# A change to a kernel

A Trainium2 kernel in raw Bass. Each change is traced through the code before it is run; then its result is given, and at the end why.

## The inputs

From the reference program:

~~~python
D_MODEL = 2048
BATCH = 1
SEQ = 512
DEPTH = 1
DEC_BATCH = 1
DEC_SEQ = 256
PAST_LEN = 128
ATTN_HEADS = 16
ATTN_HEAD_DIM = 128
ATTN_WIDTH = ATTN_HEADS * ATTN_HEAD_DIM
DILATED_PATTERNS = ((128, 1), (512, 4), (2048, 16))
N_BUCKETS = 32
BUCKET_MAX_DIST = 1024
SSM_HEADS = 32
SSM_HEAD_DIM = 64
SSM_WIDTH = SSM_HEADS * SSM_HEAD_DIM
SSM_GROUPS = 4
SSM_HEADS_PER_GROUP = SSM_HEADS // SSM_GROUPS
SSM_STATE = 128
CONV_WIDTH = 5
CHUNK = 128
CONV_CH = SSM_WIDTH + 2 * SSM_GROUPS * SSM_STATE
MIX_WIDTH = ATTN_WIDTH + SSM_WIDTH
IN_COLS = 4 * ATTN_WIDTH + SSM_WIDTH + CONV_CH + 2 * SSM_HEADS
EPS = 1e-6
kernel_name = "hybrid_dilated_attn_ssd_encoder"
_drawn_inputs = setup_inputs
def setup_inputs(seed: int = 0) -> dict:
    key = jax.random.key(seed)
    ks = jax.random.split(key, 16)
    f32 = jnp.float32
    dt0 = jnp.exp(jax.random.uniform(ks[8], (DEPTH, SSM_HEADS), f32) * (math.log(0.1) - math.log(0.001))
                  + math.log(0.001))
    dt1 = jnp.exp(jax.random.uniform(ks[9], (DEPTH, SSM_HEADS), f32) * (math.log(0.1) - math.log(0.001))
                  + math.log(0.001))
    return {
        "x_prompt": jax.random.normal(ks[0], (BATCH, SEQ, D_MODEL), f32),
        "x_sample": jax.random.normal(ks[1], (DEC_BATCH, DEC_SEQ, D_MODEL), f32),
        "pre_norm_g": 1.0 + 0.1 * jax.random.normal(ks[2], (DEPTH, D_MODEL), f32),
        "w_in": jax.random.normal(ks[3], (DEPTH, D_MODEL, IN_COLS), f32) * D_MODEL ** -0.5,
        "rel_bias_table": 0.5 * jax.random.normal(ks[4], (N_BUCKETS, ATTN_HEADS), f32),
        "attn_norm_g": 1.0 + 0.1 * jax.random.normal(ks[5], (DEPTH, ATTN_WIDTH), f32),
        "conv_w": jax.random.normal(ks[6], (DEPTH, CONV_WIDTH, CONV_CH), f32) * CONV_WIDTH ** -0.5,
        "conv_b": 0.02 * jax.random.normal(ks[7], (DEPTH, CONV_CH), f32),
        "dt_bias_fwd": dt0 + jnp.log(-jnp.expm1(-dt0)),
        "dt_bias_bwd": dt1 + jnp.log(-jnp.expm1(-dt1)),
        "a_log_fwd": jnp.log(jax.random.uniform(ks[10], (DEPTH, SSM_HEADS), f32, 1.0, 16.0)),
        "a_log_bwd": jnp.log(jax.random.uniform(ks[11], (DEPTH, SSM_HEADS), f32, 1.0, 16.0)),
        "d_skip": 1.0 + 0.1 * jax.random.normal(ks[12], (DEPTH, SSM_HEADS), f32),
        "ssm_norm_g": 1.0 + 0.1 * jax.random.normal(ks[13], (DEPTH, SSM_WIDTH), f32),
        "w_out": jax.random.normal(ks[14], (DEPTH, MIX_WIDTH, D_MODEL), f32) * MIX_WIDTH ** -0.5,
        "post_norm_g": 1.0 + 0.1 * jax.random.normal(ks[15], (DEPTH, D_MODEL), f32),
    }
def setup_inputs(seed=0):
    import zlib
    import numpy as np
    out = dict(_drawn_inputs(seed))
    spreads = {}
    factors = {'conv_b': 2.956}
    for name, (base, spread) in spreads.items():
        noise = np.random.default_rng([zlib.crc32(name.encode()), seed]).standard_normal(out[name].shape)
        drawn = base * np.exp(spread * noise) if base else spread * noise
        out[name] = __import__('jax').numpy.asarray(drawn.astype(out[name].dtype))
    for name, factor in factors.items():
        out[name] = (out[name] * factor).astype(out[name].dtype)
    return out
~~~

## The kernel

This version passes the check below. Parts that the changes do not touch are left out, as marked.

~~~python
import math
from contextlib import ExitStack
import numpy as np
import concourse.bass as bass
from concourse import mybir
P = 128
D_MODEL = 2048
SEQ, DEC_SEQ = 512, 256
T = SEQ + DEC_SEQ
HEADS, HEAD_DIM = 16, 128
WINDOWS = ((128, 1), (512, 4), (2048, 16))
N_BUCKETS, BUCKET_MAX_DIST = 32, 1024
SSM_HEADS, SSM_GROUPS = 32, 4
Q_SCALE = HEAD_DIM ** -0.5
# ... lines 15 to 17 left out
KT = D_MODEL // P
TT = T // P
PCH = SEQ // P
HALF_T = T // 2
KC = 4
NCH = KT // KC
# ... lines 24 to 37 stand in the diff
NC = CONV_TILES * NCH
HK = KT // 2
# ... lines 40 to 44 left out
STRIP = SEQ + 3 * P
BROW = 1024
# ... lines 47 to 54 left out
PAIRS = sum(r[3] for r in RUNS)
GRP = 4
STEPS = 32 // GRP
STEP_GROUPS = (4, 5, 6, 7, 0, 1, 2, 3)
# ... lines 59 to 81 left out
def encoder(nc, x_prompt, x_sample, pre_g, w_in, rel_table, attn_g, conv_w, conv_b, dtb_f, dtb_b,
# ... lines 83 to 86 left out
    ds = bass.ds
    ctx = ExitStack()
    with ctx:
# ... lines 90 to 96 left out
        def sem(name):
            return ctx.enter_context(nc.semaphore(name))
# ... lines 99 to 106 left out
        q_hi, q_lo, k_hi, k_lo = (sb(n, [P, T], f32r) for n in ("q_hi", "q_lo", "k_hi", "k_lo"))
# ... lines 108 to 121 left out
        coef_cur, loc_cur, dt_cur = cur[:, 8:36], cur[:, 36:60], cur[:, 60:84]
# ... lines 123 to 140 left out
        XW = T + 8
        xs_raw = carve(XW)
        vT, v_tok, za, xsT, zs = (carve(T) for _ in range(5))
        strip = carve(STRIP)
# ... lines 145 to 149 left out
        decay = carve(4 * T)
        er = carve(2 * T)
        cb = carve(PAIRS * P + 2 * T)
# ... lines 153 to 157 left out
        oT = stage[:, probs_at + 2 * T:probs_at + 3 * T]
# ... lines 159 to 200 left out
        ps = ctx.enter_context(nc.psum_tensor("ps", [P, 8, 512], f32))
        x_in = [sem(f"x_in{t}") for t in range(TT)]
        skip_in = sem("skip_in")
        small_in, hot_in, brow_out = sem("small_in"), sem("hot_in"), sem("brow_out")
        strip_out = sem("strip_out")
# ... lines 206 to 217 left out
            "wsum_done", "half_done", "snap_done", "comb_done", "c21_done"))
# ... lines 219 to 225 stand in the diff
        bc_conved, bc_silu, pcb_ready, pcb_read, cb_stored = (sem(n) for n in (
# ... lines 227 to 232 left out
        strip_in, decay_in, er_in, cb_in = sem("strip_in"), sem("decay_in"), sem("er_in"), sem("cb_in")
        scores_ready, sscores_ready, pt_ready, pts_ready, pv_ready, vt_ready = (sem(n) for n in (
# ... lines 235 to 237 left out
        o_out, o_sq, att_gated, ua_stored, vt_out = (sem(n) for n in (
            "o_out", "o_sq", "att_gated", "ua_stored", "vt_out"))
        conved, xs_silu, xt_ready, xt_out, xsc_done, decay_arg, decay_exp, wmat_done = (sem(n) for n in (
            "conved", "xs_silu", "xt_ready", "xt_out", "xsc_done", "decay_arg", "decay_exp", "wmat_done"))
        off_ready, off_read, diag_ready, y_gated, ys_stored = (sem(n) for n in (
            "off_ready", "off_read", "diag_ready", "y_gated", "ys_stored"))
        dve_seq = sem("dve_seq")
# ... lines 245 to 255 left out
        w_rows = w_in[0].rearrange("(k p) n -> p k n", p=P)
        w2_rows = w_out[0].rearrange("(k p) n -> p k n", p=P)
        win_chunk = lambda m: PRO_CHUNKS + m
        half_of = lambda p, n: NC + HP * p + n
        chunk_of = lambda i, m: NC + HTOT + IT_CHUNKS * i + m
        tile_of = lambda i, j: CONV_TILES + TILES * i + j
        parity_of = lambda ip, j: (1 + TILES * ip + j) % 2
# ... lines 263 to 269 left out
        def _(sp):
# ... lines 271 to 283 left out
            def load_w(n, col, c, width=P, waited=False):
                src = w_rows[:, c * KC:(c + 1) * KC, ds(col, width)]
                if not waited and (not isinstance(n, int) or n >= NCH):
                    sp.wait_ge(w_lo_done, n - NCH + 1)
                sp.dma_start(w_raw[:, c, :].rearrange("p (k n) -> p k n", k=KC)[:, :, 0:width], src
                             ).then_inc(w_in_s[c], 16)
# ... lines 290 to 299 left out
            sp.dma_start(brow_scr, brow).then_inc(brow_out, 16)
# ... lines 301 to 309 left out
            with sp.Fori(1, SSM_GROUPS) as g:
                gcol = sp.snap(g * P)
                for j, base in enumerate((COL_B, COL_C)):
                    for c in range(NCH):
# ... lines 314 to 324 stand in the diff
            def store_c1(p):
                dst = zx_scr[ds(p * (2 * P) + WIN * P, P), :]
# ... lines 327 to 431 left out
        def _(pe):
# ... lines 433 to 556 left out
            QK_PASSES = ((q_hi, k_hi), (q_hi, k_lo), (q_lo, k_hi))
            def slot(s, a, i):
# ... lines 559 to 564 stand in the diff
                                                    start=(n == 0), stop=(n == 2))
                        last.then_inc(scores_ready, 1)
                if a is not None and s == 1:
                    pe.wait_ge(biased, 6 * a + 1)
                    for t in range(2):
                        for n, (q, k) in enumerate(QK_PASSES):
                            last = nc.tensor.matmul(ps[:, 4, t * DEC_SEQ:(t + 1) * DEC_SEQ],
# ... lines 572 to 578 stand in the diff
                        for t in range(PCH):
# ... lines 580 to 586 stand in the diff
                        for t in range(2):
                            o = b * DEC_SEQ
                            last = nc.tensor.transpose(
# ... lines 590 to 596 stand in the diff
                        last = nc.tensor.matmul(ps[:, 5, :], v_tok[:, b * P:(b + 1) * P],
# ... lines 598 to 600 left out
                    for b in range(2):
                        last = nc.tensor.matmul(ps[:, 6, 0:DEC_SEQ], v_tok[:, SEQ + b * P:SEQ + (b + 1) * P],
# ... lines 603 to 609 stand in the diff
                            c = 3 * half + q
# ... lines 611 to 620 stand in the diff
                                continue
                            b, o = (bp, lc) if lc < PCH else (bs, lc - PCH)
                            for q in range(n):
                                pr = pair0 + q
                                last = nc.tensor.matmul(ps[:, b, o * P:(o + 1) * P], xsc[:, pr * P:(pr + 1) * P],
# ... lines 626 to 632 stand in the diff
                        b, o = (5, c) if c < PCH else (6, c - PCH)
                        for h in range(2):
                            last = nc.tensor.matmul(
                                ps[64 * h:64 * h + 64, b, o * P:(o + 1) * P],
                                x_tok[:, c * P + 64 * h:c * P + 64 * h + 64],
# ... lines 638 to 650 stand in the diff
                                                       vT[:, c * P:(c + 1) * P], ident)
                        last.then_inc(vt_ready, 1)
            for s in range(2 * WIN):
                j, half = divmod(s, 2)
# ... lines 655 to 681 left out
            def pair(p, pp):
                first = isinstance(p, int) and p == 0
                if not (isinstance(p, int) and p < 2):
                    pe.wait_ge(c21_done, p - 1)
                block_product(p, pp, 0, 0, y11, True)
                if first:
                    pe.wait_ge(t_lo_done, 1)
                    pe.wait_ge(tile_out, CONV_TILES)
                block_product(p, pp, 1, 2, t1, True)
                pe.wait_ge(snap_done, 3 * p + 1)
                if first:
                    pe.wait_ge(t_lo_done, 3)
                block_product(p, pp, 2, 0, t2, False)
                block_product(p, pp, 3, 1, y21, True)
                pe.wait_ge(snap_done, 3 * p + 3)
                block_product(p, pp, 4, 0, t3, False)
                block_product(p, pp, 5, 2, y22, False)
                pe.wait_ge(comb_done, 3 * p + 2)
                if first:
                    pe.wait_ge(t_lo_done, 4)
                block_product(p, pp, 6, 0, t4, False)
# ... lines 703 to 707 left out
            def iteration(i, ip, a):
                for s in range(IT_CHUNKS):
                    j, c = divmod(s, NCH)
                    if a is None and s == 0:
                        pe.wait_ge(comb_done, 3 * NP)
                        pe.wait_ge(y12_back, 2)
                    if a is None and s == NCH:
                        pe.wait_ge(c21_done, NP)
# ... lines 716 to 725 stand in the diff
                        last = nc.tensor.matmul(
                            ps[:, bank, :], m[par][:, k * T + t * P:k * T + (t + 1) * P],
# ... lines 728 to 741 left out
            def out_pair(pair):
                for par in range(2):
# ... lines 744 to 753 left out
                    for nb in range(NB):
                        unit = pair * (2 * NB) + (par * NB + nb)
                        if not (isinstance(unit, int) and unit == 0):
# ... lines 757 to 771 stand in the diff
            part(0, 0, 5, 5)
            out_pair(0)
            with pe.Fori(1, STEPS // 2 - 1) as pair:
                out_pair(pair)
            out_pair(STEPS // 2 - 1)
        @block.scalar
        def _(act):
# ... lines 779 to 793 left out
            def tile_ready(tile):
                act.wait_ge(tile_done, tile + 1)
            def tile_into(tile, parity, dst, func=ACT.Copy, scale=1.0):
                nc.scalar.activation(dst.rearrange("p (b t) -> p b t", b=2),
                                     ps[:, 2 * parity:2 * parity + 2, 0:HALF_T], func, scale=scale
                                     ).then_inc(tile_out, 1)
            def tile_hi(parity, dst, scale):
                nc.scalar.activation(dst[:, :].rearrange("p (b t) -> p b t", b=2),
                                     ps[:, 2 * parity:2 * parity + 2, 0:HALF_T], ACT.Copy, scale=scale
                                     ).then_inc(qk_hi_done, 1)
# ... lines 804 to 864 left out
            def rows_and_coefs():
# ... lines 866 to 872 left out
                act.dma_start(er_scr, er_rows).then_inc(rows_stored, 16)
                act.wait_ge(cum_ready, 3)
                nc.scalar.activation(coef[:, :], ps[:, 7, 0:PAIRS * 32], ACT.Exp).then_inc(coef_exp, 1)
            for s in range(2):
                for m in (2 * s + 4, 2 * s + 5):
                    split_hi(m, m % NCH, m // NCH)
                if s == 1:
# ... lines 880 to 885 left out
                    nc.scalar.activation(cur[0:1, 120:121], cur[0:1, 114:115], ACT.Copy).then_inc(tile_out, 1)
            act.wait_ge(h_lo_done, 2 * KT)
# ... lines 888 to 893 stand in the diff
# ... lines 894 to 897 left out
            def silu_of_gates(a):
                for dst, came in ((za, za_in), (zs, zs_in)):
# ... lines 900 to 931 stand in the diff
                    for t in range(PCH):
                        nc.scalar.activation(probs[:, t * SEQ:(t + 1) * SEQ], probs[:, t * SEQ:(t + 1) * SEQ], ACT.Exp,
                                             bias=nmx[:, t:t + 1], accum_out=lsum[:, t:t + 1]).then_inc(probs_exp, 1)
                if a is not None and s == 1:
# ... lines 936 to 938 left out
                    for t in range(2):
                        nc.scalar.activation(probs_s[:, t * DEC_SEQ:(t + 1) * DEC_SEQ],
# ... lines 941 to 965 stand in the diff
                    nc.scalar.activation(oT[:, SEQ:T], ps[:, 6, 0:DEC_SEQ], ACT.Copy).then_inc(o_out, 1)
# ... lines 967 to 1003 stand in the diff
            for s in range(2 * WIN):
                for m in (2 * s + 4, 2 * s + 5):
                    if m < WIN * NCH:
# ... lines 1007 to 1011 left out
                if s % 2:
# ... lines 1013 to 1017 left out
                    act.wait_ge(tile_out, PRO_TILES + w + 1)
                    act.dma_start(zx_scr[w * P:(w + 1) * P, :], win_buf[w % 2]).then_inc(win_out[w % 2], 16)
# ... lines 1020 to 1046 left out
            def pair(p, pp):
                first = isinstance(p, int) and p == 0
                for n in range(HP):
                    half_hi(p, pp, n)
                    if n == 2 and not first:
                        c21_of(p - 1, 1 - pp)
                    if n == 4:
                        if not first:
                            act.wait_ge(c1_out, 16 * p)
                        snapshot(p, pp, 0, 2, c1_buf[:, 0:HALF_T])
                    if n == 6:
                        if not first:
                            act.wait_ge(c2_out, 16 * p)
                        else:
                            act.wait_ge(win_out[1], 16 * (WIN // 2))
                        snapshot(p, pp, 2, 4, c2_buf[:, HALF_T:T])
                    if n == 8:
# ... lines 1064 to 1077 stand in the diff
                act.wait_ge(w_in_s[m], 16 * CONV_TILES + 16)
# ... lines 1079 to 1088 left out
            def iteration(i, ip, a, final=False):
                for s in range(IT_CHUNKS):
                    m = s + NCH
# ... lines 1092 to 1098 stand in the diff
                iteration(i, i % 2, i - 1, final=(i == HEADS - 1))
# ... lines 1100 to 1107 left out
            def m_split_first(k):
                act.wait_ge(u_first_in[k], 16)
                kt = STEP_GROUPS[0] * GRP + k
                nc.scalar.activation(m_hi[0][:, k * T:(k + 1) * T], u_first[k], ACT.Copy,
                                     scale=mix_cols[:, kt:kt + 1]).then_inc(m_hi_done, 1)
# ... lines 1113 to 1116 left out
            act.wait_ge(tile_done, CONV_TILES + TILES * HEADS)
            w2_split(0)
            for s in range(IT_CHUNKS):
# ... lines 1120 to 1129 stand in the diff
                    act.wait_ge(u_in, 16 * s)
# ... lines 1131 to 1133 left out
                nc.scalar.activation(m_hi[s % 2][:, k * T:(k + 1) * T], u_raw[:, k * T:(k + 1) * T], ACT.Copy,
                                     scale=mix_cols[:, kt:kt + 1]).then_inc(m_hi_done, 1)
# ... lines 1136 to 1160 left out
        def _(dve):
# ... lines 1162 to 1165 left out
            def settle():
                dve.wait_ge(dve_seq, seq[0] + seq[1])
# ... lines 1168 to 1211 left out
            def convolve(dst, src, tap, bias, done):
                W = T + 4
# ... lines 1214 to 1250 left out
            def tt(out, a, b, op):
                did(nc.vector.tensor_tensor(out, a, b, op))
# ... lines 1253 to 1332 left out
            def columns_of_heads(a):
                did(copy(coef_cur.rearrange("p (r h) -> p r h", h=2),
                         coef[:, :].rearrange("p (r h) -> p r h", h=32)[:, :, ds(a * 2, 2)]))
                for dst, src in ((loc_cur, loc_cols), (dt_cur, dt_cols)):
                    for d in range(2):
                        did(copy(dst[:, 12 * d:12 * d + 12].rearrange("p (h c) -> p c h", h=2),
                                 src[:, :].rearrange("p (c n) -> p c n", c=TT)[:, :, ds(a * 2 + 32 * d, 2)]))
# ... lines 1340 to 1358 stand in the diff
                    tt(part, part, own.unsqueeze(1).broadcast_to([P, 2, T]), ALU.mult)
                settle()
                nc.vector.tensor_tensor(decay[:, 0:2 * T], decay[:, 0:2 * T], decay[:, 2 * T:4 * T], ALU.add
                                        ).then_inc(wmat_done, 1)
            def tile_lo(n, parity, lo, hi, scale):
                dve.wait_ge(qk_hi_done, n + 1)
                nc.vector.scalar_tensor_tensor(
                    lo[:, :].rearrange("p (b t) -> p b t", b=2), ps[:, 2 * parity:2 * parity + 2, 0:HALF_T], scale,
# ... lines 1367 to 1375 stand in the diff
                if s == 0 and i is None:
                    dve.wait_ge(scores_ready, PCH * a + PCH)
                    dve.wait_ge(strip_in, 16 * a + 16)
                if s == 0 and i is not None:
                    columns_of_channels(a)
                    dve.wait_ge(scores_ready, PCH * a + PCH)
# ... lines 1382 to 1387 stand in the diff
                            out=probs[:, t * SEQ:(t + 1) * SEQ], in0=ps[:, 4 + t, :], in1=strip[:, o:o + SEQ],
                            scale=1.0, scalar=-3e38, op0=ALU.add, op1=ALU.max,
# ... lines 1390 to 1397 stand in the diff
                    did(nc.vector.reciprocal(rinv[:, 0:4], lsum[:, 0:4]))
                    for t in range(2):
                        o = SEQ - P - t * P
                        nc.vector.tensor_tensor_reduce(
                            out=probs_s[:, t * DEC_SEQ:(t + 1) * DEC_SEQ],
                            in0=ps[:, 4, t * DEC_SEQ:(t + 1) * DEC_SEQ], in1=strip[:, o:o + DEC_SEQ],
                            scale=1.0, scalar=-3e38, op0=ALU.add, op1=ALU.max,
# ... lines 1405 to 1411 left out
                if s == 2:
                    dve.wait_ge(probs_exp, 6 * a + 6)
                    did(nc.vector.reciprocal(rinv[:, 4:6], lsum[:, 4:6]))
                    settle()
                    for t in range(2):
# ... lines 1417 to 1437 stand in the diff
                        ins = nc.vector.tensor_tensor(
                            xsc[:, pair0 * P:(pair0 + n) * P].rearrange("p (r n) -> p r n", n=64),
                            x_tok[:, sc0 * P:(sc0 + n) * P].rearrange("p (r n) -> p r n", n=64),
# ... lines 1441 to 1451 stand in the diff
                    for d, bp, bs, p0, p1, q0 in ((0, 5, 6, P, SEQ, P), (1, 7, 4, 0, SEQ - P, 0)):
                        dve.wait_ge(off_ready, 2 * a + d + 1)
                        tt(ytmp[:, p0:p1], ps[:, bp, p0:p1], er[:, d * T + p0:d * T + p1], ALU.mult)
                        nc.vector.tensor_tensor(ytmp[:, SEQ + q0:SEQ + q0 + P], ps[:, bs, q0:q0 + P],
                                                er[:, d * T + SEQ + q0:d * T + SEQ + q0 + P], ALU.mult
                                                ).then_inc(off_read, 1)
                        settle()
                        tt(y[:, p0:p1], y[:, p0:p1], ytmp[:, p0:p1], ALU.add)
                        dve.wait_ge(off_read, 2 * a + d + 1)
# ... lines 1461 to 1467 stand in the diff
                    tt(y[:, SEQ:T], y[:, SEQ:T], ps[:, 6, 0:DEC_SEQ], ALU.add)
# ... lines 1469 to 1477 stand in the diff
            def t_lo_of(n, dst, src, hi):
                dve.wait_ge(t_hi_done, n)
                nc.vector.tensor_tensor(dst, src, hi.bitcast(f32), ALU.subtract).then_inc(t_lo_done, 1)
            def t_part(t, r):
                return t[r][:, :].rearrange("p (k t) -> p k t", t=HALF_T)
            def t_step(s):
                if s == 1:
# ... lines 1485 to 1488 left out
                    nc.vector.tensor_tensor(t_block(0), t_block(2), t_block(0), ALU.subtract).then_inc(t_sum, 1)
                if s == 4:
                    block_sum(t_block(1), 1, 1)
                    settle()
                    nc.vector.tensor_tensor(t_block(2), t_block(1), t_block(2), ALU.subtract).then_inc(t_sum, 1)
# ... lines 1494 to 1576 left out
            nc.vector.memset(xs_raw[:, 6 + T:8 + T], 0.0).then_inc(pads, 1)
            dve.wait_ge(c2_out, 16 * NP)
            did(nc.vector.memset(osq_sum[:, :], 0.0))
            def iteration(i, ip, a, final=False):
                for s in range(IT_CHUNKS):
                    m = s + NCH
# ... lines 1583 to 1589 stand in the diff
                        settle()
                        convolve_xs(i)
# ... lines 1592 to 1594 left out
            def w2_split(u):
                dve.wait_ge(w2_hi_done, u + 1)
                nc.vector.tensor_tensor(w2_lo[w2_slot(u)], w2_raw[u % 2] if u >= 2 else w2_first,
                                        w2_hi[w2_slot(u)].bitcast(f32),
                                        ALU.subtract).then_inc(w2_lo_done, 1)
            def m_split_first(k):
                dve.wait_ge(m_hi_done, k + 1)
                kt = STEP_GROUPS[0] * GRP + k
                nc.vector.scalar_tensor_tensor(
                    m_lo[0][:, k * T:(k + 1) * T], u_first[k], mix_cols[:, kt:kt + 1],
                    m_hi[0][:, k * T:(k + 1) * T].bitcast(f32), ALU.mult, ALU.subtract).then_inc(m_lo_done, 1)
                if k == 0:
                    nc.vector.tensor_tensor(ssum, u_first[0], u_first[0], ALU.mult).then_inc(usq_added, 1)
                else:
                    dve.wait_ge(usq_done, k)
                    dve.wait_ge(usq_added, k)
                    ins = nc.vector.tensor_tensor(ssum, ssum, usq_first, ALU.add)
                    ins.then_inc(ssum_ready if k == GRP - 1 else usq_added, 1)
            for s in range(IT_CHUNKS):
                step(s, HEADS - 1, None)
                if s == 1:
# ... lines 1616 to 1628 stand in the diff
            dve.wait_ge(m_hi_done, GRP)
            def m_split(s, k):
                dve.wait_ge(m_hi_done, GRP * s + k + 1)
                kt = STEP_GROUPS[s] * GRP + k
                nc.vector.scalar_tensor_tensor(
                    m_lo[s % 2][:, k * T:(k + 1) * T], u_raw[:, k * T:(k + 1) * T], mix_cols[:, kt:kt + 1],
                    m_hi[s % 2][:, k * T:(k + 1) * T].bitcast(f32), ALU.mult, ALU.subtract).then_inc(m_lo_done, 1)
# ... lines 1636 to 1704 left out
                    finish(n - 1)
# ... lines 1706 to 1712 stand in the diff
    from concourse.bass_utils import run_bass_kernel_spmd
# ... lines 1714 to 1728 left out
~~~

## The check

Each version is built for the chip and then run in the instruction-level simulator with its race detector on. The run must end, and the outputs must be finite and agree with the reference within bounds. A version can fail by a data race, a semaphore race, a deadlock, NaN or inf, wrong values, a read of memory that it has not written, or a refusal by the build. The simulator fills memory that was never written with NaN and refuses most reads of bytes that still belong to an earlier tile. The race detector takes semaphore waits and drains, with what follows from them, as order. Queue order serves between TensorE's matmuls and transposes, except in the row-tile case below; on another engine it does not order a compute instruction's write after an earlier compute instruction's read, whatever the distance. It also counts as data races, when nothing orders them, two engines on one PSUM bank and 32-partition quadrant, reads included; two matmuls from different row tiles of one tiling mode into one bank and quadrant; and two Pool instructions in which different Q7 cores both read or both write the same 16 partitions, the cores being counted from each operand's start partition. A wait on an engine's compute instruction covers its earlier compute instructions. Most reads of SBUF or PSUM bytes last written under another tensor's name are refused, padding included.

## Change 1, to the kernel above

~~~diff
--- before.py
+++ after.py
@@ -24,14 +24,14 @@
 SSM_TILES = 16
 COL_Q, COL_K, COL_V, COL_ZA, COL_ZS, COL_XS, COL_B, COL_C, COL_DT = (
     0, 2048, 4096, 6144, 8192, 10240, 12288, 12800, 13312)
-LOOP_COLS = (COL_V, COL_Q, COL_K)
-V, Q, K = range(3)
+LOOP_COLS = (COL_Q, COL_K)
+Q, K = range(2)
 TILES = len(LOOP_COLS)
 PRO_TILES = 2 * SSM_GROUPS + 1
 PRO_CHUNKS = PRO_TILES * NCH
 IT_CHUNKS = TILES * NCH
-GATE_TILES = 48
-ZX_ZA, ZX_ZS, ZX_XS = 0, 16, 32
+GATE_TILES = 64
+ZX_V, ZX_ZA, ZX_ZS, ZX_XS = 0, 16, 32, 48
 WIN = 4
 NP = (GATE_TILES - WIN) // 2
 CONV_TILES = PRO_TILES + WIN
@@ -219,7 +219,7 @@
         c1_out, c2_out, win_out = sem("c1_out"), sem("c2_out"), [sem(f"win_out{i}") for i in range(2)]
         y12_out, y12_in, y12_back = sem("y12_out"), sem("y12_in"), sem("y12_back")
         t_sum, t_hi_done, t_lo_done = sem("t_sum"), sem("t_hi_done"), sem("t_lo_done")
-        xs_in, za_in, zs_in, z_silu = sem("xs_in"), sem("za_in"), sem("zs_in"), sem("z_silu")
+        v_in, xs_in, za_in, zs_in, z_silu = (sem(n) for n in ("v_in", "xs_in", "za_in", "zs_in", "z_silu"))
         qk_hi_done = sem("qk_hi_done")
         tile_done, tile_out = sem("tile_done"), sem("tile_out")
         pads = sem("pads")
@@ -314,11 +314,11 @@
                         load_w(NCH + 2 * NCH * g + NCH * j + c, gcol + base, c)
             for m in range(WIN * NCH):
                 j, c = divmod(m, NCH)
-                load_w(win_chunk(m), COL_ZA + j * P, c)
+                load_w(win_chunk(m), COL_V + j * P, c)
             def load_raw(q, p, after=None, count=None):
                 kh, n = divmod(q, 2)
                 dst = (raw_a, raw_b, raw_c, raw_d)[q]
-                src = w_rows[:, kh * HK:(kh + 1) * HK, ds(p * (2 * P) + (COL_ZA + WIN * P + n * P), P)]
+                src = w_rows[:, kh * HK:(kh + 1) * HK, ds(p * (2 * P) + (COL_V + WIN * P + n * P), P)]
                 if after is not None:
                     sp.wait_ge(after, count)
                 sp.dma_start(dst.rearrange("p (k n) -> p k n", k=HK), src).then_inc(raw_in[q], 16)
@@ -559,6 +559,8 @@
                 if a is not None and s == 0:
                     pe.wait_ge(tile_out, tile_of(a, K) + 1)
                     pe.wait_ge(vt_out, 2 * a + 2)
+                    if not isinstance(a, int) or a > 0:
+                        pe.wait_ge(y_gated, a)
                     for t in range(PCH):
                         for n, (q, k) in enumerate(QK_PASSES):
                             last = nc.tensor.matmul(ps[:, 4 + t, :], q[:, t * P:(t + 1) * P], k[:, 0:SEQ],
@@ -572,7 +574,7 @@
                                                     q[:, SEQ + t * P:SEQ + (t + 1) * P], k[:, SEQ:T],
                                                     start=(n == 0), stop=(n == 2))
                     last.then_inc(sscores_ready, 1)
-                if a is not None and s == 3:
+                if a is not None and s == 2:
                     pe.wait_ge(normed, 6 * a + 4)
                     pe.wait_ge(biased, 6 * a + 6)
                     for b in range(PCH):
@@ -580,7 +582,7 @@
                             last = nc.tensor.transpose(ps[:, 4 + b, t * P:(t + 1) * P],
                                                        probs[:, t * SEQ + b * P:t * SEQ + (b + 1) * P], ident)
                         last.then_inc(pt_ready, 1)
-                if a is not None and s == 4:
+                if a is not None and s == 3:
                     pe.wait_ge(normed, 6 * a + 6)
                     pe.wait_ge(pt_out_act, 2 * a + 1)
                     for b in range(2):
@@ -590,7 +592,7 @@
                                 ps[:, 4, o + t * P:o + (t + 1) * P],
                                 probs_s[:, t * DEC_SEQ + b * P:t * DEC_SEQ + (b + 1) * P], ident)
                     last.then_inc(pts_ready, 1)
-                if a is not None and s == 5:
+                if a is not None and s == 3:
                     pe.wait_ge(pt_out_act, 2 * a + 2)
                     pe.wait_ge(pt_out_dve, 2 * a + 2)
                     for b in range(PCH):
@@ -603,7 +605,7 @@
                                                 pT_s[:, b * DEC_SEQ:(b + 1) * DEC_SEQ],
                                                 start=(b == 0), stop=(b == 1))
                     last.then_inc(pv_ready, 1)
-                if a is not None and s == 6:
+                if a is not None and s == 4:
                     pe.wait_ge(xs_silu, a + 1)
                     for half, bank in ((0, 7), (1, 4)):
                         for q in range(3):
@@ -611,10 +613,12 @@
                             last = nc.tensor.transpose(ps[:, bank, q * P:(q + 1) * P],
                                                        xsT[:, c * P:(c + 1) * P], ident)
                         last.then_inc(xt_ready, 1)
-                if a is not None and s == 8:
+                if a is not None and s == 6:
                     pe.wait_ge(o_out, 2 * a + 2)
                     pe.wait_ge(xsc_done, a + 1)
-                    pe.wait_ge(cb_in, 16 * a + 16)
+                    pe.wait_ge(cb_in, 16 * (a // 4) + 16)
+                    if i is not None:
+                        pe.wait_ge(vt_out, 2 * i + 2)
                     for d, (bp, bs) in enumerate(((5, 6), (7, 4))):
                         for rd, lc, sc0, n, pair0 in RUNS:
                             if rd != d:
@@ -626,7 +630,7 @@
                                                         cb[:, pr * P:(pr + 1) * P], start=(q == 0),
                                                         stop=(q == n - 1))
                         last.then_inc(off_ready, 1)
-                if a is not None and s == 10:
+                if a is not None and s == 7:
                     pe.wait_ge(off_read, 2 * a + 1)
                     pe.wait_ge(wmat_done, a + 1)
                     for c in range(TT):
@@ -638,13 +642,11 @@
                                 decay[:, h * T + c * P:h * T + (c + 1) * P], start=True, stop=True)
                         if c in (PCH - 1, TT - 1):
                             last.then_inc(diag_ready, 1)
-                if a is not None and s == 11:
-                    pe.wait_ge(y_gated, a + 1)
-                if i is not None and s == 11:
-                    pe.wait_ge(tile_out, tile_of(i, V) + 1)
+                if i is not None and s == 5:
+                    pe.wait_ge(v_in, 16 * i + 16)
                     if a is not None:
-                        pe.wait_ge(off_read, 2 * a + 2)
-                    for half, bank in ((0, 7), (1, 4)):
+                        pe.wait_ge(o_out, 2 * a + 2)
+                    for half, bank in ((0, 5), (1, 6)):
                         for q in range(3):
                             c = 3 * half + q
                             last = nc.tensor.transpose(ps[:, bank, q * P:(q + 1) * P],
@@ -716,10 +718,10 @@
                     gemm_chunk(chunk_of(i, s), tile_of(i, j), parity_of(ip, j), c)
                     slot(s, a, i)
             iteration(0, 0, None)
-            with pe.Fori(0, HEADS // 2 - 1) as g:
+            iteration(1, 1, 0)
+            with pe.Fori(1, HEADS // 2) as g:
+                iteration(2 * g, 0, 2 * g - 1)
                 iteration(2 * g + 1, 1, 2 * g)
-                iteration(2 * g + 2, 0, 2 * g + 1)
-            iteration(HEADS - 1, 1, HEADS - 2)
             def part(par, slot, bank, t):
                 for k in range(GRP):
                     for p, (m, w) in enumerate(((m_hi, w2_hi), (m_hi, w2_lo), (m_lo, w2_hi))):
@@ -757,15 +759,15 @@
                             out_unit(step, par, unit, nb)
             for s in range(IT_CHUNKS):
                 slot(s, HEADS - 1, None)
-                if s == 6:
+                if s == 4:
                     pe.wait_ge(tile_out, CONV_TILES + TILES * HEADS)
                     pe.wait_ge(m_lo_done, GRP)
                     pe.wait_ge(w2_lo_done, 1)
                     part(0, 0, 0, 0)
                     part(0, 0, 1, 1)
-                if s == 8:
+                if s == 6:
                     part(0, 0, 2, 2)
-                if s == 10:
+                if s == 7:
                     part(0, 0, 3, 3)
             sums_of_squares(0)
             part(0, 0, 4, 4)
@@ -888,6 +890,14 @@
             for q, h in enumerate((h_hi, h_lo)):
                 act.dma_start(y12_scr[q * P:(q + 1) * P, :].rearrange("p (k t) -> p k t", k=HK),
                               h_block(h, 0, 1).bitcast(f32)).then_inc(y12_out, 16)
+            def make_strips(h, part):
+                n = P // 4
+                act.dma_start(strip_scr[h * P:(h + 2) * P, :].rearrange("(h p) t -> h p t", h=2)[:, part * n:(part + 1) * n, :],
+                              bass.AP(brow_scr.tensor, h * BROW + P - 1 - part * n, [[BROW, 2], [-1, n], [1, STRIP]])
+                              ).then_inc(strip_out, 16)
+            act.wait_ge(brow_out, 16)
+            for part in range(4):
+                make_strips(0, part)
             bc_steps(0, None)
             with act.Fori(0, SSM_GROUPS - 1) as g:
                 bc_steps(g + 1, g)
@@ -900,32 +910,40 @@
                     act.wait_ge(came, 16 * a + 16)
                     nc.scalar.activation(dst, dst, ACT.Silu).then_inc(z_silu, 1)
             def exp_of_decays(a):
+                act.wait_ge(decay_in, 16 * a + 16)
+                for r in range(24):
+                    ins = nc.scalar.activation(decay[:, r * P:(r + 1) * P], decay[:, r * P:(r + 1) * P], ACT.Relu,
+                                               bias=loc_cur[:, r:r + 1], scale=-1.0)
+                ins.then_inc(decay_arg, 1)
                 act.wait_ge(decay_arg, a + 1)
-                nc.scalar.activation(decay, decay, ACT.Exp).then_inc(decay_exp, 1)
+                nc.scalar.activation(decay, decay, ACT.Exp, scale=-1.0).then_inc(decay_exp, 1)
             def load_decays(a):
                 act.dma_start(decay.rearrange("p (d n) -> p d n", d=2),
-                              loc_scr.rearrange("(d h) t -> d (h t)", d=2)[:, ds(a * 2 * T, 2 * T)]
+                              loc_scr.rearrange("(d h) t -> d (h t)", d=2)[:, a * 2 * T:(a + 1) * 2 * T]
                               .partition_broadcast(P)).then_inc(decay_in, 16)
                 for h in range(2):
                     act.dma_start(er[64 * h:64 * h + 64, :].rearrange("p (d n) -> p d n", d=2),
-                                  er_scr.rearrange("(d h) t -> d (h t)", d=2)[:, ds(a * 2 * T + h * T, T)]
+                                  er_scr.rearrange("(d h) t -> d (h t)", d=2)[:, (2 * a + h) * T:(2 * a + h + 1) * T]
                                   .partition_broadcast(64)).then_inc(er_in, 16)
-                act.dma_start(cb, cb_scr[ds((a // 4) * P, P), :]).then_inc(cb_in, 16)
+                if a % 4 == 0:
+                    act.dma_start(cb, cb_scr[a // 4 * P:(a // 4 + 1) * P, :]).then_inc(cb_in, 16)
             def load_strip(i):
-                act.dma_start(strip, strip_scr[ds(i * P, P), :]).then_inc(strip_in, 16)
-            def load_gate(dst, base, i, done):
-                act.dma_start(dst, zx_scr[ds(i * P + base * P, P), :]).then_inc(done, 16)
+                act.wait_ge(strip_out, 64 * (i // 2) + 64)
+                act.dma_start(strip, strip_scr[i * P:(i + 1) * P, :]).then_inc(strip_in, 16)
+            def load_zx(dst, base, i, done):
+                act.dma_start(dst, zx_scr[(i + base) * P:(i + base + 1) * P, :]).then_inc(done, 16)
             def load_xs(i):
-                act.dma_start(xs_raw[:, 2:2 + SEQ], zx_scr[ds(i * P + ZX_XS * P, P), 0:SEQ]).then_inc(xs_in, 16)
-                act.dma_start(xs_raw[:, 6 + SEQ:6 + T], zx_scr[ds(i * P + ZX_XS * P, P), SEQ:T]).then_inc(xs_in, 16)
+                row = (i + ZX_XS) * P
+                act.dma_start(xs_raw[:, 2:2 + SEQ], zx_scr[row:row + P, 0:SEQ]).then_inc(xs_in, 16)
+                act.dma_start(xs_raw[:, 6 + SEQ:6 + T], zx_scr[row:row + P, SEQ:T]).then_inc(xs_in, 16)
             def step(s, a, i, ip=0):
                 if a is None and s == 0:
                     act.wait_ge(pads, 3)
+                    load_zx(vT, ZX_V, 0, v_in)
                     load_xs(0)
-                    act.wait_ge(strip_out, 16 * (HEADS // 2))
                     load_strip(0)
-                    load_gate(za, ZX_ZA, 0, za_in)
-                    load_gate(zs, ZX_ZS, 0, zs_in)
+                    load_zx(za, ZX_ZA, 0, za_in)
+                    load_zx(zs, ZX_ZS, 0, zs_in)
                     load_decays(0)
                 if a is not None and s == 0:
                     act.wait_ge(negmax, 2 * a + 1)
@@ -941,25 +959,24 @@
                                              probs_s[:, t * DEC_SEQ:(t + 1) * DEC_SEQ], ACT.Exp,
                                              bias=nmx[:, PCH + t:PCH + t + 1],
                                              accum_out=lsum[:, PCH + t:PCH + t + 1]).then_inc(probs_exp, 1)
-                if a is not None and i is None and s == 1:
                     exp_of_decays(a)
-                if i is not None and s == 3:
-                    tile_ready(tile_of(i, V))
-                    act.wait_ge(tile_out, tile_of(i, V))
-                    tile_into(tile_of(i, V), parity_of(ip, V), vT)
-                if a is not None and s == 3:
+                if a is not None and s == 2:
                     for b in range(2):
                         act.wait_ge(pt_ready, 4 * a + b + 1)
                         nc.scalar.activation(pT[:, b * SEQ:(b + 1) * SEQ], ps[:, 4 + b, :], ACT.Copy
                                              ).then_inc(pt_out_act, 1)
-                if a is not None and s == 4:
+                if i is not None and s == 3:
+                    tile_ready(tile_of(i, Q))
+                    if a is not None:
+                        act.wait_ge(sscores_ready, a + 1)
+                    tile_hi(parity_of(ip, Q), q_hi, Q_SCALE)
+                if a is not None and s == 3:
                     act.wait_ge(pts_ready, a + 1)
                     nc.scalar.activation(pT_s, ps[:, 4, :], ACT.Copy).then_inc(pts_out, 1)
                     silu_of_gates(a)
                     if i is not None:
                         silu_of_xs(a)
                         load_xs(i)
-                if a is not None and s == 5:
                     act.wait_ge(pv_ready, 2 * a + 1)
                     nc.scalar.activation(oT[:, 0:SEQ], ps[:, 5, :], ACT.Copy).then_inc(o_out, 1)
                     act.wait_ge(pv_ready, 2 * a + 2)
@@ -967,37 +984,37 @@
                     act.wait_ge(o_out, 2 * a + 2)
                     act.wait_ge(xs_silu, a + 1)
                     nc.scalar.activation(sqT[:, 0:T], oT, ACT.Square).then_inc(o_sq, 1)
-                if a is not None and s == 6:
+                if a is not None and s == 4:
                     for half, bank in ((0, 7), (1, 4)):
                         act.wait_ge(xt_ready, 2 * a + half + 1)
                         nc.scalar.activation(x_tok[:, half * HALF_T:(half + 1) * HALF_T], ps[:, bank, 0:HALF_T],
                                              ACT.Copy).then_inc(xt_out, 1)
-                    if i is not None:
-                        exp_of_decays(a)
-                    act.wait_ge(att_gated, a + 1)
-                    act.dma_start(u_scr[ds(a * P, P), :], oT).then_inc(ua_stored, 16)
-                    if i is not None:
-                        load_gate(za, ZX_ZA, i, za_in)
-                if i is not None and s == 7:
-                    tile_ready(tile_of(i, Q))
-                    if a is not None:
-                        act.wait_ge(sscores_ready, a + 1)
-                    tile_hi(parity_of(ip, Q), q_hi, Q_SCALE)
-                if a is not None and s == 9:
-                    act.wait_ge(ua_stored, 16 * a + 16)
-                if a is not None and s == 10:
-                    act.wait_ge(y_gated, a + 1)
-                    act.dma_start(u_scr[ds((a + HEADS) * P, P), :], y).then_inc(ys_stored, 16)
-                    if i is not None:
-                        load_gate(zs, ZX_ZS, i, zs_in)
-                        load_decays(i)
-                if i is not None and s == 11:
-                    tile_ready(tile_of(i, K))
-                    tile_hi(parity_of(ip, K), k_hi, 1.0)
-                    for half, bank in ((0, 7), (1, 4)):
+                if i is not None and s == 5:
+                    for half, bank in ((0, 5), (1, 6)):
                         act.wait_ge(vt_ready, 2 * i + half + 1)
                         nc.scalar.activation(v_tok[:, half * HALF_T:(half + 1) * HALF_T], ps[:, bank, 0:HALF_T],
                                              ACT.Copy).then_inc(vt_out, 1)
+                    if i + 1 < HEADS:
+                        load_zx(vT, ZX_V, i + 1, v_in)
+                    if i + 2 < HEADS:
+                        for part in range(2):
+                            make_strips(i // 2 * 2 + 2, 2 * (i % 2) + part)
+                if a is not None and s == 5:
+                    act.wait_ge(att_gated, a + 1)
+                    act.dma_start(u_scr[a * P:(a + 1) * P, :], oT).then_inc(ua_stored, 16)
+                    if i is not None:
+                        load_zx(za, ZX_ZA, i, za_in)
+                if a is not None and s == 6:
+                    act.wait_ge(ua_stored, 16 * a + 16)
+                if i is not None and s == 7:
+                    tile_ready(tile_of(i, K))
+                    tile_hi(parity_of(ip, K), k_hi, 1.0)
+                if a is not None and s == 7:
+                    act.wait_ge(y_gated, a + 1)
+                    act.dma_start(u_scr[(a + HEADS) * P:(a + HEADS + 1) * P, :], y).then_inc(ys_stored, 16)
+                    if i is not None:
+                        load_decays(i)
+                        load_zx(zs, ZX_ZS, i, zs_in)
             def t_hi_of(n, dst, src):
                 act.wait_ge(t_sum, n)
                 nc.scalar.activation(dst, src, ACT.Copy).then_inc(t_hi_done, 1)
@@ -1064,14 +1081,9 @@
                         snapshot(p, pp, 0, 6, c1_buf[:, HALF_T:T])
                     if first and n == 3:
                         t_hi_of(4, h_block(h_hi, 0, 1), h_block(h_lo_f, 0, 1))
-            def make_strips(h):
-                act.dma_start(strip_scr[h * P:(h + 2) * P, :],
-                              bass.AP(brow_scr.tensor, h * BROW + P - 1, [[BROW, 2], [-1, P], [1, STRIP]])
-                              ).then_inc(strip_out, 16)
-            for p in range(HEADS // 2):
-                pair(p, p % 2)
-                make_strips(2 * p)
-            with act.Fori(HEADS // 4, NP // 2) as g:
+            pair(0, 0)
+            pair(1, 1)
+            with act.Fori(1, NP // 2) as g:
                 pair(2 * g, 0)
                 pair(2 * g + 1, 1)
             def split_first(m):
@@ -1092,7 +1104,7 @@
                     if not (final and m >= IT_CHUNKS):
                         split_hi(chunk_of(i, m), m % NCH, tile_of(i, m // NCH))
                     step(s, a, i, ip)
-                    if final and s == 11:
+                    if final and s == 7:
                         silu_of_xs(i)
             iteration(0, 0, None)
             for i in range(1, HEADS):
@@ -1120,10 +1132,10 @@
                 step(s, HEADS - 1, None)
                 if s == 1:
                     m_split_first(0)
-                if s == 4:
+                if s == 3:
                     for k in range(1, GRP):
                         m_split_first(k)
-                if s == 7:
+                if s == 5:
                     w2_split(1)
             def m_split(s, k):
                 if k == 0:
@@ -1340,19 +1352,13 @@
             def convolve_xs(a):
                 dve.wait_ge(xs_in, 32 * a + 32)
                 convolve(conv, xs_raw, lambda k: tap_cur[:, k:k + 1], bias_cur, conved)
-            def decay_exponents(a):
-                dve.wait_ge(decay_in, 16 * a + 16)
-                dv = decay.rearrange("p (r n) -> p r n", n=P)
-                tt(dv, dv, loc_cur.unsqueeze(2).broadcast_to([P, 24, P]), ALU.subtract)
-                settle()
-                nc.vector.tensor_scalar(decay, decay, 0.0, None, ALU.min).then_inc(decay_arg, 1)
             def decay_times_dt(a):
                 dve.wait_ge(decay_exp, a + 1)
                 dv = decay.rearrange("p (r n) -> p r n", n=P)
                 tt(dv, dv, dt_cur.unsqueeze(2).broadcast_to([P, 24, P]), ALU.mult)
             def weights_in_chunks(a):
                 settle()
-                dve.wait_ge(cb_in, 16 * a + 16)
+                dve.wait_ge(cb_in, 16 * (a // 4) + 16)
                 for d in range(2):
                     part = decay[:, 2 * T * d:2 * T * (d + 1)].rearrange("p (h n) -> p h n", h=2)
                     own = cb[:, PAIRS * P + T * d:PAIRS * P + T * (d + 1)]
@@ -1367,9 +1373,9 @@
                     hi[:, :].bitcast(f32).rearrange("p (b t) -> p b t", b=2), ALU.mult, ALU.subtract
                     ).then_inc(tile_out, 1)
             def step(s, a, i, ip=0):
+                if i is not None and s == 3:
+                    tile_lo(2 * i, parity_of(ip, Q), q_lo, q_hi, Q_SCALE)
                 if i is not None and s == 7:
-                    tile_lo(2 * i, parity_of(ip, Q), q_lo, q_hi, Q_SCALE)
-                if i is not None and s == 11:
                     tile_lo(2 * i + 1, parity_of(ip, K), k_lo, k_hi, 1.0)
                 if a is None:
                     return
@@ -1382,6 +1388,9 @@
                     dve.wait_ge(strip_in, 16 * a + 16)
                     columns_of_heads(a)
                 if s == 0:
+                    if a > 0:
+                        dve.wait_ge(ys_stored, 16 * a)
+                        dve.wait_ge(ua_stored, 16 * a)
                     for t in range(PCH):
                         o = SEQ - P - t * P
                         nc.vector.tensor_tensor_reduce(
@@ -1390,8 +1399,6 @@
                             accum_out=mx[:, t:t + 1]).then_inc(biased, 1)
                     dve.wait_ge(biased, 6 * a + 4)
                     nc.vector.tensor_scalar(nmx[:, 0:4], mx[:, 0:4], -1.0, None, ALU.mult).then_inc(negmax, 1)
-                    if i is None:
-                        decay_exponents(a)
                 if s == 1:
                     dve.wait_ge(sscores_ready, a + 1)
                     dve.wait_ge(probs_exp, 6 * a + 4)
@@ -1417,21 +1424,21 @@
                         nc.vector.tensor_scalar(probs_s[:, t * DEC_SEQ:(t + 1) * DEC_SEQ],
                                                 probs_s[:, t * DEC_SEQ:(t + 1) * DEC_SEQ],
                                                 rinv[:, 4 + t:5 + t], None, ALU.mult).then_inc(normed, 1)
-                    if i is not None:
-                        convolve_xs(a)
-                if s == 3:
                     for b in (2, 3):
                         dve.wait_ge(pt_ready, 4 * a + b + 1)
                         copy(pT[:, b * SEQ:(b + 1) * SEQ], ps[:, 4 + b, :]).then_inc(pt_out_dve, 1)
                     if i is not None:
-                        decay_exponents(a)
-                if s == 5:
+                        convolve_xs(a)
+                if s == 3:
+                    decay_times_dt(a)
+                if s == 4:
+                    weights_in_chunks(a)
                     dve.wait_ge(o_sq, a + 1)
                     tt(osq_sum[:, :], osq_sum[:, :], sqT[:, 0:T], ALU.add)
                     settle()
                     dve.wait_ge(z_silu, 2 * a + 1)
                     nc.vector.tensor_tensor(oT, oT, za, ALU.mult).then_inc(att_gated, 1)
-                if s == 6:
+                if s == 5:
                     dve.wait_ge(xt_out, 2 * a + 2)
                     dve.wait_ge(pv_ready, 2 * a + 1)
                     for d, lc, sc0, n, pair0 in RUNS:
@@ -1441,11 +1448,7 @@
                             coef_cur[:, 2 * pair0:2 * (pair0 + n)].unsqueeze(2).broadcast_to([P, 2 * n, 64]),
                             ALU.mult)
                     ins.then_inc(xsc_done, 1)
-                    if i is not None:
-                        decay_times_dt(a)
-                if s == 7 and i is not None:
-                    weights_in_chunks(a)
-                if s == 8:
+                if s == 6:
                     dve.wait_ge(xs_silu, a + 1)
                     did(nc.vector.tensor_scalar(y, xsT, skip_cur, None, ALU.mult))
                     dve.wait_ge(er_in, 32 * a + 32)
@@ -1461,7 +1464,7 @@
                         tt(y[:, SEQ + q0:SEQ + q0 + P], y[:, SEQ + q0:SEQ + q0 + P],
                            ytmp[:, SEQ + q0:SEQ + q0 + P], ALU.add)
                         settle()
-                if s == 10:
+                if s == 7:
                     dve.wait_ge(diag_ready, 2 * a + 1)
                     tt(y[:, 0:SEQ], y[:, 0:SEQ], ps[:, 5, :], ALU.add)
                     dve.wait_ge(diag_ready, 2 * a + 2)
@@ -1469,9 +1472,6 @@
                     settle()
                     dve.wait_ge(z_silu, 2 * a + 2)
                     nc.vector.tensor_tensor(y, y, zs, ALU.mult).then_inc(y_gated, 1)
-                if s == 11:
-                    dve.wait_ge(ys_stored, 16 * a + 16)
-                    dve.wait_ge(ua_stored, 16 * a + 16)
             def block_sum(dst, kh, th):
                 did(nc.vector.tensor_tensor(dst, h_block(h_hi, kh, th).bitcast(f32), h_block(h_lo, kh, th).bitcast(f32),
                                             ALU.add))
@@ -1583,7 +1583,7 @@
                     if not (final and m >= IT_CHUNKS):
                         split_lo(chunk_of(i, m), m % NCH)
                     step(s, a, i, ip)
-                    if final and s == 11:
+                    if final and s == 7:
                         dve.wait_ge(y_gated, i)
                         columns_of_channels(i)
                         columns_of_heads(i)
@@ -1616,13 +1616,9 @@
                     w2_split(0)
                     m_split_first(0)
                 if s == 3:
-                    decay_times_dt(HEADS - 1)
-                if s == 4:
                     for k in range(1, GRP):
                         m_split_first(k)
-                if s == 6:
-                    weights_in_chunks(HEADS - 1)
-                if s == 10:
+                if s == 7:
                     w2_split(1)
             dve.wait_ge(ua_stored, 16 * HEADS)
             dve.wait_ge(m_lo_done, GRP)
@@ -1706,7 +1702,7 @@
             finish(len(LAST_ORDER) - 1)
 _INS = ["x_prompt", "x_sample", "pre_norm_g", "w_in", "rel_bias_table", "attn_norm_g", "conv_w", "conv_b",
         "dt_bias_fwd", "dt_bias_bwd", "a_log_fwd", "a_log_bwd", "d_skip", "ssm_norm_g", "w_out", "post_norm_g"]
-_SCRATCH = [("zx_scr", (48 * 128, 768)), ("y12_scr", (2 * 128, 3072)), ("u_scr", (2 * 16 * 128, 768)), ("brow_scr", (16, 1024)), ("strip_scr", (16 * 128, 896)),
+_SCRATCH = [("zx_scr", (64 * 128, 768)), ("y12_scr", (2 * 128, 3072)), ("u_scr", (2 * 16 * 128, 768)), ("brow_scr", (16, 1024)), ("strip_scr", (16 * 128, 896)),
             ("loc_scr", (64, 768)), ("er_scr", (64, 768)), ("cb_scr", (4 * 128, PAIRS * 128 + 2 * 768))]
 def kernel(**inputs):
     import concourse.bacc as bacc
~~~

### Trace

1. Hunks in order.
- Constants: V leaves `LOOP_COLS`. TILES 3→2, IT_CHUNKS 12→8, GATE_TILES 64, NP 22→30, CONV_TILES still 9+4=13.
- Semaphore `v_in` is new.
- SP: weight columns start at `COL_V`.
- PE slots renumbered 0..7: a `y_gated` wait enters s=0, V transposes move to banks 5/6 at s=5, `cb_in` counts by `a // 4`. Loop peeled to `iteration(1, 1, 0)` plus Fori(1, 8).
- ACT: `make_strips` in quarters, decay arguments on ACT through `loc_cur`, `load_zx` fills vT, steps renumbered, pair loop rerolled.
- DVE: `decay_exponents` gone, waits on the two store semaphores moved to s=0, steps renumbered.
- `zx_scr` grows to 64*128 rows.

2. Do tile numbers and addresses agree? Tile 13+2i+j has parity 1+j; `(1 + TILES * ip + j) % 2` gives 1+j for ip 0 and 1. `m = s + NCH` reaches 11, and `tile_of(i, 2)` equals `tile_of(i+1, 0)`. Columns: p=29, n=1 starts at 7424+4096+512+128 = 12160 and ends at 12288, the end of XS. The store at p=29 starts at row 7424+512 = 7936; its pair of tiles ends at 8192 = 64*128. V, za, zs and xs are contiguous in `w_in`, so 0, 16, 32, 48 name the right rows. ACT pairs: 0, 1, then g=1..14 gives 2..29, thirty in all.

3. PE trips: iteration(0), iteration(1, 1, 0), then g=1 gives (2, a=1), (3, a=2), and g=7 gives (14, 13), (15, 14). The tail takes a=15. `a // 4` is taken on a loop expression here; the printed lines do not show the builder's treatment of that form, so no fault is drawn from it. `a > 0` on DVE needs an integer; its driving loop, lines 1592 to 1594, is left out. ACT's printed loop is `for i in range(1, HEADS)`.

4. PSUM at s=0: scores of head a write banks 4..7. Does anything still read them from head a-1? DVE's last read is the diag add on banks 5 and 6, before the `y_gated` increment. `pe.wait_ge(y_gated, a)` covers it and DVE's earlier reads of 7 and 4. At a=0 no predecessor exists. V copies are covered by `vt_out` 2a+2.

5. PSUM at s=2..4. Probs transposes fill 4..7. ACT copies 4, 5 and DVE copies 6, 7. The probs_s transposes reuse 4 after `pt_out_act` 2a+1. PV takes 5 after 2a+2 and 6 after `pt_out_dve` 2a+2. x transposes take 7 and 4. Bank 7 was released by `pt_out_dve`. Bank 4 was read by the pT_s copy; the lines before the sample PV, 598 to 600, are left out. In any case PE waits for `xs_silu`, but ACT issues that after the pT_s copy at s=3 when i is given, and in the tail it came earlier, so there the release rests on lines 598 to 600, which the change leaves as they were.

6. PSUM at s=5..7. V transposes write 5 and 6; PV results there were read by ACT before `o_out` 2a+2, which PE awaits. Off products then rewrite 5 and 6: `pe.wait_ge(vt_out, 2 * i + 2)` orders ACT's V copies first. Off products in 7 and 4 follow `xsc_done`, before which DVE waits `xt_out` 2a+2. Diag reuses 5 and 6 after `off_read` 2a+1, whose increment covers the earlier bank-5 read. At i=0 there is no head, but PE waited `comb_done` 90 at s=0 and `c21_done` 30 at s=4, before s=5.

7. vT and v_tok. vT for head 0 is loaded at ACT s=0, for i+1 at s=5 after `vt_ready` 2i+2, so PE has finished reading. PE waits `v_in` 16i+16, with one load outstanding at a time. v_tok is rewritten after `vt_ready`, later in PE order than the PV of a. Could the earlier first load at s=0 land on prologue data under vT? The aliases and ACT's lines 1079 to 1088 are left out. Printed: it sits behind `pads` 3, beside za, zs and xs_raw loads from the same carve that already stood there.

8. Decay on ACT: who writes `loc_cur` first? DVE's `columns_of_heads(a)` precedes its s=0 reductions and `negmax`; ACT at s=0 has waited `negmax` 2a+1. A wait on an engine's compute instruction covers its earlier compute instructions, so the bias is ready. The overwrite for the next head follows DVE's wait on `decay_exp`, which covers the Relus. Values: Relu(col-row), then exp of its negative, equals exp(min(row-col, 0)). The 24 blocks follow (d, h, c) in both decay and loc_cur. ACT waits for its own `decay_arg` between the two passes, which the separate engine stages need.

9. Reload of decay, er and cb comes after `y_gated` a+1, which follows diag, off products and the er reads. cb loads at heads 0, 4, 8, 12; a=3 waits 16 and a=4 waits 32. The second load cannot issue before head 3 is gated, so no count is met early.

10. Strips: four quarters give 64 before head 0. i=0 and i=1 add two each, making 128; `load_strip(2)` waits 64*1+64 = 128. Could head 3's wait be met by later parts? Head 2's load already waited for 128 before iteration 2 issues more. Last: i=13 completes pair 14, total 512 = 64*7+64. Source offset P-1-32*part with step -1 reproduces row p at P-1-p.

The early `brow_out` wait: SP stores brow at line 300, ahead of the later B/C loads. Its preceding waits are not printed; no cycle is visible.

11. Removed DVE waits. oT is a slice laid over the probs area. At s=0 DVE now waits `ys_stored` and `ua_stored` 16a before writing probs. ACT issues both stores in the preceding iteration, so head 1 waits 16 and head 15 waits 240. oT written at ACT s=3 follows `pv_ready`, hence all transposes.

12. q_hi is rewritten at s=3 after `sscores_ready` a+1; q_lo follows `qk_hi_done`, k likewise at s=7. Cycle check at s=3: ACT needs gemm chunk 3, split earlier, then PV, which needs DVE's s=2. Of PE's slots, DVE's s=2 needs slot 2 only. At s=7 ACT does K first, then waits `y_gated`; DVE's K low part comes first and PE's diag waits on neither store. The next four chunks were split at s=4..7. No cycle.

13. Tail: DVE's m splits at s=3 need ACT's after its s=3, which needs PV but not DVE's s=4. PE's `part` at s=4 follows. m_hi's aliases are left out.

14. Forecast: a pass. The riskiest new access is the V transpose into banks 5 and 6, closed by `o_out` before it and `vt_out` 2i+2 after it. Residual risk is the unseen aliasing under the earlier vT load and the expression `a // 4` on PE.

Verdict before the run: it passes the check (chance of passing: 76 in 100).

### Result

The version failed with a data race.

~~~text
PsumBankConflict: PSUM bank conflict (core 0): DVE READ(ps) and the earlier PE WRITE(ps) both use PSUM bank 6, partitions 0-31, and nothing orders them: the earlier instruction is PE instruction #10889 and engine DVE is only synchronized with PE instructions through #10874.
Prior Instruction I-3921 :  PE Matmult out=[dt.float32@ps_set+3074:[[4096, 128], [1, 1]]] in=[dt.float32@sq_c_60_set+640:[[768, 128], [1, 1]], dt.float32@loc_dt_64_set+256:[[768, 128], [1, 128]]] start_tensor_calc=True stop_tensor_calc=True tile_size=(128, 128) tile_position=(0, 0) 
Current Instruction I-11366 : DVE TensorTensor wait:S[diag_ready]>=32 out=[dt.float32@stage_68_set+6024:[[20112, 128], [1, 256]]] in=[dt.float32@stage_68_set+6024:[[20112, 128], [1, 256]], dt.float32@ps_set+3072:[[4096, 128], [1, 256]]] op=AluOpType.add  update:S[dve_seq]++1
~~~

## Trying a fix

The PE line is #10889, a one-column matmul at ps+3074: bank 6, column 2. It is likely from `sums_of_squares(0)`, whose body is left out. The DVE line reads ps+3072, 256 columns, after `diag_ready` 32: head 15's sample add `tt(y[:, SEQ:T], ...)`. That read follows the diag products, but nothing holds PE after them. Before the change `slot` waited for `y_gated` a+1 at s=11, the tail included. The change deleted this and waits for `y_gated` a only at the next head's s=0; head 15 has no next head. PE needs `y_gated` 16 before the tail's sums, which also frees banks 4, 5 and 7; waiting inside every s=7 slot would undo the move. The same slip dropped DVE's final `ys_stored` 256, while `ua_stored` 256 remains after the tail; it needs restoring there.

~~~diff
--- before.py
+++ after.py
@@ -770,4 +770,5 @@
                 if s == 7:
                     part(0, 0, 3, 3)
+            pe.wait_ge(y_gated, HEADS)
             sums_of_squares(0)
             part(0, 0, 4, 4)
@@ -1622,4 +1623,5 @@
                     w2_split(1)
             dve.wait_ge(ua_stored, 16 * HEADS)
+            dve.wait_ge(ys_stored, 16 * HEADS)
             dve.wait_ge(m_lo_done, GRP)
             dve.wait_ge(m_hi_done, GRP)
~~~

`y_gated` reaches 16 after DVE's last PSUM add, so every read of banks 4 to 7 precedes PE's sums. DVE's tail step 7 needs only diag products already issued, so no cycle forms. ACT issues the last y store on `y_gated` 16 without needing later DVE work, so `ys_stored` reaches 256. All fifteen earlier heads' slots ran before the reported access. The remaining risk is a second fault in the unprinted output phase or its aliases. Chance of passing: 86 in 100.

The patched version passed the check.

The run confirms the two waits together; neither hunk was run alone, the `ys_stored` wait is unproven, and the patched version was not run on a chip. The `y_gated` wait cures the race, since the `ys_stored` wait comes after the reported read on DVE and cannot order it; it gives up only the tail overlap that the change had opened by accident. That the write comes from `sums_of_squares(0)` stays an inference, because its body is left out. The forecast's "needs only diag products already issued" is false: DVE's tail step 7 also waits for `z_silu` 32, which ACT supplies at s=3.

## Why change 1 failed

The deciding rule, in the check's text and the Trainium skill's PSUM page, is that two engines must not be unordered on one bank and quadrant, whichever columns they use. The page measures `PSUM_COLLISION` and wrong reads, so a chip is exposed too.

Before the change, `pe.wait_ge(y_gated, a + 1)` at s == 11 protected the sums and the parts in banks 4 and 5, because `y_gated` follows both diagonal adds on DVE.

The trace in hindsight. Step 4 is true of what it asks, the scores of head a against the reads of head a-1, but it stopped there: its "`pe.wait_ge(y_gated, a)` covers it" serves only where another head's scores follow. Step 3 had noted "The tail takes a=15", yet what PE writes after slot 7 there was not asked. The deleted wait was not listed with the accesses it had guarded.

Step 13 treated the tail but did not go past `part` at s=4 on PE. Of the printed calls after the loop, `part(0, 0, 4, 4)` and `part(0, 0, 5, 5)` name banks 4 and 5 outright, and `sums_of_squares(0)`, whose body is not printed, was not asked about. PE's last printed wait on DVE's reads is `off_read` 2a+1, which covers neither diagonal add nor the second off-product read of bank 4.

Step 11 made the same omission on DVE: its moved waits end at 240, and the removed `dve.wait_ge(ys_stored, 16 * a + 16)` had reached 256 in the tail. Whether that alone fails was not run; the patched version restores it. Step 14's forecast of a pass was false: it took banks 5 and 6 at s=5 as the riskiest access and missed their later use, and its list of residual risks left out the tail.

To carry over. When a wait at the end of a loop body is moved to the start of the next trip, check what the engine does after the last trip. List the memory it touches there, PSUM banks included, and the other engine's accesses and the stores that the old wait covered; each conflicting pair still needs an order, from that wait or from another.
